# A change to a kernel

A Trainium2 kernel in raw Bass. Each change is traced through the code before it is run; then its result is given, and at the end why.

## The inputs

From the reference program:

~~~python
D_MODEL = 1024
BATCH = 1
SEQ = 256
DEPTH = 2
HEAD_DIM = 64
GROUP_W = D_MODEL // 4
MIX_W = 4 * GROUP_W
DIFF_HEADS = GROUP_W // HEAD_DIM
DIFF_QK_DIM = HEAD_DIM // 2
CONV_W = GROUP_W
CONV_KERNEL = 31
GMLP_HEADS = GROUP_W // HEAD_DIM
GMLP_W = GROUP_W
CHUNK = 128
FOX_HEADS = GROUP_W // HEAD_DIM
FOX_W = GROUP_W
D_FF = ((8 * D_MODEL // 3 + 127) // 128) * 128
Q_BLOCK = 128
N_MOD = 9
EPS = 1e-6
NEG_INF = -1e30
DIFF_Q0 = 0
DIFF_K0 = DIFF_Q0 + DIFF_HEADS * 2 * DIFF_QK_DIM
DIFF_V0 = DIFF_K0 + DIFF_HEADS * 2 * DIFF_QK_DIM
CONV0 = DIFF_V0 + DIFF_HEADS * HEAD_DIM
GMLP0 = CONV0 + 2 * CONV_W
FOX_Q0 = GMLP0 + 2 * GMLP_W
FOX_K0 = FOX_Q0 + FOX_W
FOX_V0 = FOX_K0 + FOX_W
FOX_F0 = FOX_V0 + FOX_W
IN_COLS = FOX_F0 + FOX_HEADS
HG_HEADS = 4
HG_DK = 128
HG_DV = 128
HG_WIDTH = HG_HEADS * HG_DK
HG_CHUNK = 64
AT_HEADS = 8
AT_KV_HEADS = 2
AT_HEAD_DIM = 64
AT_WIDTH = AT_HEADS * AT_HEAD_DIM
AT_KV_WIDTH = AT_KV_HEADS * AT_HEAD_DIM
WINDOW = 128
ATT_BLOCK = 128
def setup_inputs(seed=0):
    out = dict(first_inputs(seed))
    for name, value in second_inputs(seed + 1).items():
        if name != "x":
            out[name + "_2"] = value
    return out
def setup_inputs(seed=0):
    import zlib
    import numpy as np
    out = dict(_drawn_inputs(seed))
    spreads = {}
    factors = {'diff_qk_g': 5.321,
     'diff_out_g': 3.071,
     'conv_b': 4.621,
     'conv_norm_g': 3.65,
     'conv_norm_b': 8.0,
     'gmlp_norm_g': 7.01,
     'gmlp_norm_b': 8.0,
     'fox_qk_g': 8.0}
    for name, (base, spread) in spreads.items():
        noise = np.random.default_rng([zlib.crc32(name.encode()), seed]).standard_normal(out[name].shape)
        drawn = base * np.exp(spread * noise) if base else spread * noise
        out[name] = __import__('jax').numpy.asarray(drawn.astype(out[name].dtype))
    for name, factor in factors.items():
        out[name] = (out[name] * factor).astype(out[name].dtype)
    return out
~~~

## The kernel

This version passes the check below. Parts that the changes do not touch are left out, as marked.

~~~python
from contextlib import ExitStack
import concourse.bass as bass
from concourse import mybir
ALU = mybir.AluOpType
ACT = mybir.ActivationFunctionType
AX = mybir.AxisListType
F32 = mybir.dt.float32
F32R = mybir.dt.float32r
BF16 = mybir.dt.bfloat16
I32 = mybir.dt.int32
U8 = mybir.dt.uint8
P = 128
EPS = 1e-6
NEG = -1e30
GELU_A = 0.044715
GELU_B = -2.0 * 0.7978845608028654
LAM_INIT = (0.8 - 0.6, 0.8 - 0.6 * 0.7408182206817179)
MAGIC = 1597463007.0
# ... lines 19 to 24 stand in the diff
    def __call__(self, ins):
        ins.then_inc(self.sem, 1)
        self.k += 1
        self.eng.wait_ge(self.sem, self.k)
def program(nc, x, c, ada_w, ada_b, norm_g, ffn1_w_in, ffn1_w_out, ffn2_w_in, ffn2_w_out, w_in, w_out,
            diff_qk_g, diff_lambda, diff_out_g, conv_w, conv_b, conv_norm_g, conv_norm_b, gmlp_norm_g,
            gmlp_norm_b, gmlp_ws, gmlp_bs, fox_qk_g, fox_fb, norm_gains_2, w_ffn1_gate_2, w_ffn1_up_2,
            w_ffn1_down_2, w_in_2, hgrn_lower_bounds_2, hgrn_head_gain_2, attn_sinks_2, w_branch_hgrn_2,
            w_branch_attn_2, w_out_2, w_ffn2_gate_2, w_ffn2_up_2, w_ffn2_down_2, out):
    LAYERS, D, NADA = ada_w.shape
    S = x.shape[1]
    KC = D // P
    DFF = ffn1_w_out.shape[1]
    GROUPS = DFF // 256
    UNIT = 2048
    LOADED = 64
    CONVK = conv_w.shape[1]
# ... lines 42 to 45 left out
    with ExitStack() as ctx:
# ... lines 47 to 58 left out
        gain = sb("gain", [P, D])
# ... lines 60 to 63 left out
        rstat = sb("rstat", [P, 2, 4])
# ... lines 65 to 103 left out
        xs = u8[:, :].rearrange("p (a d) -> p a d", a=2)
        hid32 = u8[:, 0:512].rearrange("p (a f) -> p a f", a=2)
        prod = sq8[:, 0:512].rearrange("p (a f) -> p a f", a=2)
        rtmp = sq8[:, 0:1024].rearrange("p (f d) -> p f d", f=2)
        junk = sq8[:, 1024:2048].rearrange("p (f d) -> p f d", f=2)
        sig = sq8[:, 1536:2048].rearrange("p (a f) -> p a f", a=2)
# ... lines 110 to 164 left out
        ps = ctx.enter_context(nc.psum_tensor("ps", [P, 8, 512], F32))
        ACC, PVB, XT, HT, MB = 2, 5, 6, 6, 7
        def sem(name):
            return ctx.enter_context(nc.semaphore(name))
        raw_loaded = [sem(f"raw_loaded{i}") for i in range(3)]
        hi_done, lo_done, unit_used = sem("hi_done"), sem("lo_done"), sem("unit_used")
        x_loaded, c_loaded, out_stored = sem("x_loaded"), sem("c_loaded"), sem("out_stored")
        stage_loaded, smalls_loaded = sem("stage_loaded"), sem("smalls_loaded")
        ada0_loaded = [sem(f"ada0_loaded{i}") for i in range(6)]
        ada0_used = sem("ada0_used")
        adag_loaded, adag_used = sem("adag_loaded"), sem("adag_used")
        adam_loaded = [sem(f"adam_loaded{i}") for i in range(2)]
        adam_used = sem("adam_used")
        acc_zeroed, acc_init, accg_init = sem("acc_zeroed"), sem("acc_init"), sem("accg_init")
        mod_summed, mod_read = sem("mod_summed"), sem("mod_read")
        gate0_summed, gate0_read = sem("gate0_summed"), sem("gate0_read")
        gain_loaded, gate_loaded = sem("gain_loaded"), sem("gate_loaded")
        consts_ready, consts2_ready, dconsts_ready = sem("consts_ready"), sem("consts2_ready"), sem("dconsts_ready")
        ones_ready, bias_loaded = sem("ones_ready"), sem("bias_loaded")
        setup_turned, setup_kept = sem("setup_turned"), sem("setup_kept")
        cond_made, cond_turned, root0_made = sem("cond_made"), sem("cond_turned"), sem("root0_made")
        x0_made = [sem("x0_made0"), sem("x0_made1")]
        dve_step, pe_step, act_step, pool_step = sem("dve_step"), sem("pe_step"), sem("act_step"), sem("pool_step")
        sp_waited, pool_waited, dve_waited = sem("sp_waited"), sem("pool_waited"), sem("dve_waited")
# ... lines 189 to 195 stand in the diff
        tail_turned, tail_hidh, tail_hid = sem("tail_turned"), sem("tail_hidh"), sem("tail_hid")
        diag_ready, diag_used = sem("diag_ready"), sem("diag_used")
        ms_ready, y_ready = sem("ms_ready"), sem("y_ready")
        z_copied = [sem("z_copied0"), sem("z_copied1")]
        mix_names = ("convsig", "conv_in", "conv_done", "foxqk_sq", "foxqk_r", "foxqk", "diffqk_sq", "diffqk",
                     "fx", "fl", "foxcum", "scores", "scores_read", "nmax", "probs", "pnorm", "pturned", "pt",
                     "pv", "outh", "o", "gu_sq", "gu_t", "gu_e", "gu", "lnv", "lny", "gv", "gmix", "dout_sq",
                     "gmixed", "cmean", "cvar_sq", "cexp", "cy", "dout", "craw",
                     "sq", "lam", "sigm", "silu", "hz", "hz1", "hz2", "hz3", "hz4", "ld", "le", "lx", "lmm", "sunk", "esink",
                     "hpv", "hsq", "gates", "branch", "mixed", "mixh", "hcum", "taken", "hgs", "hfin", "att_read")
        s = {n: sem(n) for n in mix_names}
        def cols8(w, l, at, n=256):
            return w.rearrange("l (c p) n -> l p c n", p=P)[l, :, :, at:at + n]
        def half4(w, l, half, at):
            v = w.rearrange("l (h c p) n -> (l h) p c n", c=4, p=P)
            return v[2 * l + half:2 * l + half + 1, :, :, bass.ds(at, 256)].rearrange("l p c n -> p (l c) n")
# ... lines 212 to 295 left out
        def _(sp):
# ... lines 297 to 299 left out
            def load(L, k, pieces, i=0):
                sp.wait_ge(lo_done, L.unit(k, i) + 1)
                sp.sem_inc(sp_waited, 1)
# ... lines 303 to 329 left out
            for L in layers():
                for kind, j, k0 in parts(L.b):
                    n, l = L.sub(j), L.l
                    m = n + 1 if n < 5 else 0
                    if kind == "ffn":
# ... lines 335 to 345 left out
                        def tile_of(two, odd, t):
                            q = 3 * odd + t
                            sp.wait_ge(adam_used, 24 * (m - 1) + 6 * two + (q + 1))
                            sp.sem_inc(sp_waited, 1)
# ... lines 350 to 353 left out
                        def group(i, two=None, odd=0):
                            tiles = m and two is not None
# ... lines 356 to 362 left out
                            if n == 0 and two is None and i == 0:
# ... lines 364 to 366 left out
                            if n == 0 and two is not None:
                                sp.wait_ge(adag_used, 2 * two + (odd + 1))
                                sp.sem_inc(sp_waited, 1)
# ... lines 370 to 385 left out
                    def tiles(i):
                        for q in (2 * i - 6, 2 * i - 5):
                            if 0 <= q < 24:
                                sp.wait_ge(adam_used, 24 * (m - 1) + q + 1)
                                sp.sem_inc(sp_waited, 1)
# ... lines 391 to 422 left out
            for a in range(2):
                sp.wait_ge(h_ready, 4 * (SUBS - 1) + 2 * a + 2)
# ... lines 425 to 460 left out
        def _(pe):
# ... lines 462 to 486 left out
            for a in range(2):
                pe.wait_ge(xs_ready, 2 * a + 2)
                for kc in range(KC):
                    ins = pe.transpose(turned0(kc)[:, a * P:a * P + P], xs[:, a, kc * P:kc * P + P], ident[:, :])
# ... lines 491 to 497 left out
            def first_turn(L):
                pe.wait_ge(minus_ready, 1)
                for f in range(2):
# ... lines 501 to 503 left out
                    for hh in range(2):
                        pe.wait_ge(xh_ready, 2 * f + hh + 1)
                        for a in range(2):
                            for q in (2 * hh, 2 * hh + 1):
                                kc, tok = 4 * f + q, slice(a * P, a * P + P)
# ... lines 509 to 511 left out
                    for a in range(2):
                        for q in range(4):
                            kc, tok = 4 * f + q, slice(a * P, a * P + P)
# ... lines 515 to 543 left out
            def turn_x(n, a, f):
                pe.wait_ge(xs_ready, 4 * n + 2 * a + f + 1)
                if a:
                    pe.wait_ge(x_ready, 4 * n + f + 1)
                for q in range(4):
                    ins = pe.matmul(ps[:, XT + f, q * P:q * P + P],
                                    xs[:, a, 512 * f + q * P:512 * f + q * P + P], ident[:, :], is_transpose=True,
                                    start=(q == 0), stop=True, skip_group_check=True)
                ins.then_inc(xt_done, 1)
            def rest_x(n, a, f):
                pe.wait_ge(xh_ready, 4 * n + 2 * a + f + 1)
                pe.matmul(ps[:, XT + f, :], minus[:, :], xh[:, 4 * f:4 * f + 4, a * P:a * P + P], start=False, stop=True,
                          skip_group_check=True).then_inc(rest_done, 1)
            def ffn(L, n, j, k0):
                g0, h0, m = L.ffn(j) * GROUPS, L.ffn(j) * (GROUPS - 1), (n + 1 if n < 5 else 0)
                def gate_up(k, a, half):
                    wh, wl = as4(whi, k % 3), as4(wlo, k % 3)
                    t = slice(a * P, a * P + P)
# ... lines 562 to 566 left out
                def gate_up_first(k, a, half, part):
                    wh, wl = as4(whi, k % 3), as4(wlo, k % 3)
                    t = slice(a * P, a * P + P)
# ... lines 570 to 580 left out
                def turn_last(a):
                    pe.wait_ge(h32_ready, 2 * (g0 + GROUPS - 1) + a + 1)
                    for f in range(2):
                        ins = pe.transpose(ps[:, HT + a, f * P:f * P + P],
                                           hid32[:, a, f * P:f * P + P], ident[:, :])
                    ins.then_inc(tail_turned, 1)
                def turn_hid(g):
                    pe.wait_ge(h32_ready, 2 * (g0 + g) + 2)
                    for f in range(2):
                        for a in range(2):
                            ins = pe.transpose(ps[:, HT, f * S + a * P:f * S + a * P + P],
                                               hid32[:, a, f * P:f * P + P], ident[:, :])
                    ins.then_inc(ht_done, 1)
                def down(k, a, fs=(0, 1), last=False):
                    wh, wl = as2(whi, k % 3), as2(wlo, k % 3)
                    t = slice(a * P, a * P + P)
# ... lines 597 to 599 left out
                            ah, al = lasth[:, 2 * a + f, :], lastl[:, 2 * a + f, :]
                        for b in range(2):
                            ins = tok3(ps[:, ACC + 2 * a + b, :], ah, al,
                                       wh[:, f, 512 * b:512 * b + 512], wl[:, f, 512 * b:512 * b + 512],
                                       skip_group_check=True)
                    return ins
                def zero_sums():
                    for b in range(4):
                        pe.matmul(ps[:, ACC + b, :], zerow[:, :], zerow[:, 0:1].to_broadcast([P, 512]), start=True,
                                  stop=True, skip_group_check=True)
                if n:
                    turn_x(n, 0, 0)
                    split_ready(L, k0)
                    gate_up_first(k0, 0, 0, 0)
                    turn_x(n, 0, 1)
                    gate_up_first(k0, 0, 0, 1)
                    split_ready(L, k0 + 1)
                    gate_up_first(k0 + 1, 0, 1, 0)
                    gate_up_first(k0 + 1, 0, 1, 1).then_inc(gu_ready, 1)
                    turn_x(n, 1, 0)
                    zero_sums()
                    gate_up_first(k0, 1, 0, 0)
                    turn_x(n, 1, 1)
                    gate_up_first(k0, 1, 0, 1).then_inc(unit_used, 1)
                    gate_up_first(k0 + 1, 1, 1, 0)
                    gate_up_first(k0 + 1, 1, 1, 1).then_inc(unit_used, 1)
                else:
                    first_turn(L)
                    zero_sums()
                def group(i, k, g, sums=None, last=False):
                    if not isinstance(i, int):
                        k, g = k0, i
                    ki = 0 if isinstance(i, int) else i
                    between = sums or (lambda q: None)
                    split_ready(L, k + 2, ki)
                    pe.wait_ge(h32_ready, 2 * (g0 + g) + 1)
                    gate_up(k + 2, 0, 0)
                    between(0)
                    pe.wait_ge(h32_ready, 2 * (g0 + g) + 2)
                    gate_up(k + 2, 1, 0).then_inc(unit_used, 1)
                    between(1)
                    turn_hid(g)
                    split_ready(L, k + 3, ki)
# ... lines 643 to 692 left out
            def scores(L, st, q, k, base, width, gates=False):
# ... lines 694 to 700 left out
                for r0 in sorted({base(h)[0] for h in range(4)}):
                    if last is not None:
# ... lines 703 to 784 left out
            def mix1(L, n, j, k0):
# ... lines 786 to 825 left out
                def branch(q, order):
                    wh, wl = as4(whi, (at + q) % 3), as4(wlo, (at + q) % 3)
                    split_ready(L, at + q)
                    for r, kcs in order:
                        for kc in kcs:
                            if q >= 2:
                                ah, al = xh[:, kc, :], xl[:, kc, :]
                            elif kc < 2:
# ... lines 834 to 841 left out
                def project(u, a):
# ... lines 843 to 846 left out
                    t = slice(a * P, a * P + P)
# ... lines 848 to 902 left out
            def mix0(L, n, j, k0):
# ... lines 904 to 928 left out
                def project(e, a):
# ... lines 930 to 932 left out
                    t = slice(a * P, a * P + P)
# ... lines 934 to 1005 left out
        def _(act):
# ... lines 1007 to 1010 left out
            act.activation(csig[0:KC, :], craw[0:KC, :], ACT.Sigmoid).then_inc(act_setup, 1)
# ... lines 1012 to 1019 left out
                ins.then_inc(setup_kept, 1)
            def setup_exps():
                act.wait_ge(s["lam"], 1)
                act.activation(lamb[:, 4:8], lamb[:, 0:4], ACT.Exp)
                act.activation(lbt[:, 2:4, :], lbt[:, 0:2, :], ACT.Exp).then_inc(act_setup, 1)
            def setup_log():
                act.wait_ge(s["lam"], 2)
                act.activation(lbt[:, 5, :], lbt[:, 4, :], ACT.Ln).then_inc(act_setup, 1)
            def hi(L, k, i=0):
                act.wait_ge(raw_loaded[k % 3], LOADED * L.turn(k, i) + LOADED)
                act.wait_ge(unit_used, L.unit(k, i) + 1)
                if L.b == 0 and unit_form(L, k) == "F":
                    act.activation(as8(whi, k % 3)[:, :, 0:4], as8(raw, k % 3)[:, :, 0:4],
                                   ACT.Copy).then_inc(hi_done, 1)
                else:
                    act.activation(whi[:, k % 3, :], raw[:, k % 3, :], ACT.Copy).then_inc(hi_done, 1)
            def used(L, k, i=0):
# ... lines 1037 to 1042 stand in the diff
                if f == 0:
                    acc_ready(act, n, a)
                if a:
                    act.wait_ge(ysq_ready, 4 * (n - 6) + f + 1)
                    if n < SUBS - 1:
                        act.wait_ge(sq_ready, 4 * (n + 1) + f + 1)
                act.activation(junk[:, f, :], ps[:, ACC + 2 * a + f, :], ACT.Square, scale=scale,
                               accum_out=psq[:, 2 * a + f:2 * a + f + 1]).then_inc(ysq_ready, 1)
            def upper_x(n, a, f):
                act.wait_ge(xt_done, 4 * n + 2 * a + f + 1)
                act.activation(xh[:, 4 * f:4 * f + 4, a * P:a * P + P],
                               ps[:, XT + f, :].rearrange("p (c t) -> p c t", c=4), ACT.Copy).then_inc(xh_ready, 1)
            def lower_x(n, a, f):
                act.wait_ge(rest_done, 4 * (n - 1) + 2 * a + f + 1)
                act.activation(xl[:, 4 * f:4 * f + 4, a * P:a * P + P],
                               ps[:, XT + f, :].rearrange("p (c t) -> p c t", c=4), ACT.Copy).then_inc(x_ready, 1)
            def boundary(n, L, k0):
                post = n - 1 if n > 6 else None
                scale = 1.0 / 32 if (n - 1) % 3 == 1 else 1.0 / 16
                if post is not None:
                    post_square(post, 0, 0, scale)
                    post_square(post, 0, 1, scale)
                if n == SUBS:
# ... lines 1066 to 1071 stand in the diff
                    post_square(post, 1, 0, scale)
                    post_square(post, 1, 1, scale)
                hi(L, k0 + 1)
                upper_x(n, 0, 0)
                if PARTS[n % 3] == "mix":
                    upper_x(n, 0, 1)
                    lower_x(n, 0, 0)
# ... lines 1079 to 1096 stand in the diff
                    upper_x(n, 1, 1)
                    lower_x(n, 1, 0)
                else:
                    lower_x(n, 1, 0)
                    upper_x(n, 1, 1)
                lower_x(n, 1, 1)
            def first():
                act.wait_ge(x_loaded, 16)
                for a in range(2):
                    for f in range(2):
                        if a:
                            act.wait_ge(sq_ready, f + 1)
                        act.activation(junk[:, f, :], h[:, a, 512 * f:512 * f + 512], ACT.Square, scale=1.0 / 32,
                                       accum_out=ssq[:, 2 * a + f:2 * a + f + 1]).then_inc(sq_ready, 1)
                L = layers()[0]
                hi(L, 0)
                act.wait_ge(root0_made, 1)
                for a in range(2):
                    act.activation(xs[:, a, :], h[:, a, :], ACT.Copy, scale=rstat[:, a, 1:2]).then_inc(xs_ready, 2)
                def rounded(f):
                    for hh in range(2):
                        act.wait_ge(x0_made[f], hh + 1)
                        c = slice(2 * hh, 2 * hh + 2)
# ... lines 1120 to 1123 left out
                for q in range(4):
                    ins = act.activation(x0[:, q, :], ps[:, 2 + q // 2, (q % 2) * S:(q % 2) * S + S], ACT.Identity,
                                         bias=mod0[:, 0, 0, q:q + 1], scale=mod0[:, 0, 1, q:q + 1])
# ... lines 1127 to 1130 left out
                rounded(1)
            def summed(m, q):
                act.wait_ge(mod_summed, SUMS[m] + q + 1)
                if q < 2:
                    act.activation(shift[:, 512 * q:512 * q + 512], ps[:, sumb(m), :], ACT.Copy).then_inc(mod_read, 1)
                else:
                    act.activation(gate[:, m % 2, 512 * (q - 4):512 * (q - 4) + 512], ps[:, sumb(m), :], ACT.Copy,
                                   scale=1.0 if m % 3 == 1 else 0.5).then_inc(mod_read, 1)
            def gate0(q):
                act.wait_ge(gate0_summed, q + 1)
                act.activation(gate[:, 0, 512 * q:512 * q + 512], ps[:, MB, :], ACT.Copy,
                               scale=0.5).then_inc(gate0_read, 1)
            def ffn(L, n, j, k0):
                g0, h0, m = L.ffn(j) * GROUPS, L.ffn(j) * (GROUPS - 1), (n + 1 if n < 5 else 0)
                def sigmoid(g, a, k=0, i=0):
                    if a:
# ... lines 1147 to 1153 stand in the diff
                                   ACT.Copy).then_inc(hidh_ready, 1)
                def upper_last(a):
                    act.wait_ge(tail_turned, 2 * L.ffn(j) + a + 1)
                    act.activation(lasth[:, 2 * a:2 * a + 2, :],
                                   ps[:, HT + a, 0:S].rearrange("p (c t) -> p c t", c=2),
                                   ACT.Copy).then_inc(tail_hidh, 1)
                if n == 0:
                    hi(L, k0 + 2)
                sigmoid(0, 0)
                sigmoid(0, 1, k0 + 1)
                hi(L, k0 + 3)
                with act.Fori(0, GROUPS - 3) as i:
                    hi(L, k0 + 4, i)
                    upper(i)
                    hi(L, k0 + 5, i)
                    sigmoid(i + 1, 0)
# ... lines 1170 to 1204 left out
                if n < SUBS - 1:
                    hi(L, k + 9)
                upper_last(1)
            def rs(st, e, y, ms):
                act.wait_ge(ms_ready, e + 1)
                st(act.activation(y, ms, ACT.Ln, bias=epsc[:, 0:1]))
                act.activation(y, y, ACT.Exp, scale=-0.5).then_inc(y_ready, 1)
# ... lines 1212 to 1230 left out
            def mix1(L, n, j, k0):
# ... lines 1232 to 1236 left out
                def decay(n):
# ... lines 1238 to 1240 left out
                    act.activation(e[:, :, 0:b], e[:, :, 0:b], ACT.Exp, scale=-1.0)
# ... lines 1242 to 1260 left out
                st(act.activation(u8h[0], u8h[0], ACT.Exp, scale=-1.0))
# ... lines 1262 to 1271 left out
                st(act.activation(sq8h[0], sq8h[0], ACT.Exp, scale=-1.0))
# ... lines 1273 to 1275 left out
                act.activation(sq8h[1], HQ[:, :, :].rearrange("p h t -> p (h t)"), ACT.Sigmoid).then_inc(s["sigm"], 1)
# ... lines 1277 to 1311 left out
                act.activation(u8h[0], HG[:, :, :].rearrange("p h t -> p (h t)"), ACT.Sigmoid).then_inc(s["sigm"], 1)
                copied(L, 14)
                gb = GA[:, 8:16, :].rearrange("p c t -> p (c t)")
                act.activation(gb, gb, ACT.Sigmoid).then_inc(s["gates"], 1)
# ... lines 1316 to 1333 left out
                act.activation(ga, ga, ACT.Sigmoid).then_inc(s["gates"], 1)
# ... lines 1335 to 1344 left out
            def mix0(L, n, j, k0):
# ... lines 1346 to 1358 left out
                act.activation(zt["cg"], zt["cg"], ACT.Sigmoid, scale=-GELU_B).then_inc(s["gu_e"], 1)
# ... lines 1360 to 1364 left out
                st(act.activation(w, w, ACT.Exp, scale=-1.0))
# ... lines 1366 to 1378 left out
                copy(7, ACT.Sigmoid)
# ... lines 1380 to 1397 left out
                act.activation(zt["dq"], zt["dq"], ACT.Sigmoid, scale=-GELU_B).then_inc(s["gu_e"], 1)
# ... lines 1399 to 1414 left out
                act.activation(zt["cg"], zt["ca"], ACT.Square, scale=2.0).then_inc(s["sq"], 1)
# ... lines 1416 to 1422 left out
                act.activation(zt["cg"], zt["ca"], ACT.Sigmoid).then_inc(s["cexp"], 1)
# ... lines 1424 to 1435 left out
            boundary(SUBS, None, 0)
        @block.vector
        def _(dve):
            tt, ts, stt = dve.tensor_tensor, dve.tensor_scalar, dve.scalar_tensor_tensor
# ... lines 1440 to 1456 left out
            def root(w, low, high, eps):
                m, y, t = w[:, 0:1], w[:, 1:2], w[:, 2:3]
                st(stt(m, low, eps, high, ALU.add, ALU.add))
                ts(y.bitcast(I32), m.bitcast(I32), -0.5, MAGIC, ALU.mult, ALU.add)
                st(ts(w[:, 3:4], m, -0.5, None, ALU.mult))
                for _ in range(3):
                    st(stt(t, y, y, w[:, 3:4], ALU.mult, ALU.mult))
                    st(stt(y, t, 1.5, y, ALU.add, ALU.mult))
                return y
            dve.wait_ge(consts_ready, 1)
            ts(minus[:, :], ident[:, :], -1.0, None, ALU.mult).then_inc(minus_ready, 1)
            def ada_first(i):
# ... lines 1469 to 1475 left out
                stt(o, adaf[:, i % 6], condT[:, 0, k:k + 1], o, ALU.mult, ALU.add).then_inc(ada0_used, 1)
            def first_roots():
                dve.wait_ge(sq_ready, 4)
                m, y, u, half = (rstat[:, :, i] for i in range(4))
                two = ssq[:, :].rearrange("p (a f) -> p a f", a=2)
                st(stt(m, two[:, :, 0], EPS, two[:, :, 1], ALU.add, ALU.add))
                ts(y.bitcast(I32), m.bitcast(I32), -0.5, MAGIC, ALU.mult, ALU.add)
                st(ts(half, m, -0.5, None, ALU.mult))
                for _ in range(3):
                    st(tt(u, y, y, ALU.mult))
                    st(tt(u, u, half, ALU.mult))
                    st(stt(y, u, 1.5, y, ALU.add, ALU.mult))
                dve.sem_inc(root0_made, 1)
            def mod_columns(f):
                dve.wait_ge(mod_summed, 2 * f + 2)
                stt(mod0[:, f, 1, :], ps[:, 6 + f, 4:8], 1.0, condT[:, 1, 4 * f:4 * f + 4], ALU.add, ALU.mult)
                dve.tensor_copy(mod0[:, f, 0, :], ps[:, 6 + f, 0:4]).then_inc(mod_read, 2)
            def rest_first(f):
                for hh in range(2):
                    dve.wait_ge(xh_ready, 2 * f + hh + 1)
                    o = slice(4 * f + 2 * hh, 4 * f + 2 * hh + 2)
# ... lines 1497 to 1539 left out
            def level_masks(part):
# ... lines 1541 to 1549 left out
                for n in ((1,), (2, 3, 4), (5, 6, 7))[part]:
                    b = 1 << (n - 1)
                    st(ts(ge, xf, float(b), None, ALU.is_ge))
                    st(stt(hmask[:, n, :], xf, float(2 * b), ge, ALU.is_lt, ALU.mult))
            def lo(L, k, i=0):
                dve.wait_ge(hi_done, L.unit(k, i) + 1)
                if L.b == 0 and unit_form(L, k) == "F":
                    a = [as8(t, k % 3)[:, :, 0:4] for t in (wlo, raw, whi)]
                else:
                    a = [t[:, k % 3, :] for t in (wlo, raw, whi)]
                tt(a[0], a[1], a[2].bitcast(F32), ALU.subtract).then_inc(lo_done, 1)
            def used(L, k, i=0):
                dve.wait_ge(unit_used, L.unit(k, i) + 4)
            def newton(st, e, ms, y, t, r):
                dve.wait_ge(y_ready, e + 1)
                st(tt(t, y, y, ALU.mult))
                st(stt(t, ms, EPS, t, ALU.add, ALU.mult))
                st(ts(t, t, -0.5, 1.5, ALU.mult, ALU.add))
                st(tt(r, y, t, ALU.mult))
            def residual(n, a, f):
                if f == 0:
                    acc_ready(dve, n, a)
                o = ps[:, accb(n, a) + f, :]
                d = h[:, a, 512 * f:512 * f + 512]
                st(tt(rtmp[:, f, :], o, gate[:, n % 2, 512 * f:512 * f + 512], ALU.mult))
                tt(d, d, rtmp[:, f, :], ALU.add).then_inc(h_ready, 1)
            def post_scaled(n, a, f):
                dve.wait_ge(ysq_ready, 4 * (n - 6) + 2 * a + f + 1)
                if a:
                    dve.wait_ge(h_ready, 4 * n + f + 1)
                st(tt(rtmp[:, f, :], ps[:, ACC + 2 * a + f, :], gate[:, n % 2, 512 * f:512 * f + 512], ALU.mult))
            def post_root(n, a):
                return root(pstat[:, a, :], psq[:, 2 * a:2 * a + 1], psq[:, 2 * a + 1:2 * a + 2],
                            EPS if n % 3 == 1 else 4 * EPS)
            def post_residual(n, a, f, y):
                d = h[:, a, 512 * f:512 * f + 512]
                stt(d, rtmp[:, f, :], y, d, ALU.mult, ALU.add).then_inc(h_ready, 1)
            def finish(n, a):
                if n < 6:
                    residual(n, a, 0)
                    residual(n, a, 1)
                else:
                    post_scaled(n, a, 0)
                    post_scaled(n, a, 1)
                    y = post_root(n, a)
                    post_residual(n, a, 0, y)
                    post_residual(n, a, 1, y)
            def norm_root(n, a):
                dve.wait_ge(sq_ready, 4 * n + 2 * a + 2)
                root(rstat[:, a, :], ssq[:, 2 * a:2 * a + 1], ssq[:, 2 * a + 1:2 * a + 2], EPS)
            def gained(n, a, f):
                c = slice(512 * f, 512 * f + 512)
                return tt(xs[:, a, c], h[:, a, c], gain[:, c], ALU.mult)
            def scale_x(n, a, f):
                o = xs[:, a, 512 * f:512 * f + 512]
                c = slice(512 * f, 512 * f + 512)
                r = rstat[:, a, 1:2]
                if n < 6:
                    if f:
                        st(gained(n, a, f))
                    stt(o, o, r, shift[:, c], ALU.mult, ALU.add).then_inc(xs_ready, 1)
# ... lines 1611 to 1617 stand in the diff
                    return
                if n < 6:
                    dve.wait_ge(mod_read, SUMS[n] + 6)
                    gained(n, 0, 0)
                else:
                    dve.wait_ge(gate_loaded, 16 * (n - 5))
                norm_root(n, 0)
                scale_x(n, 0, 0)
                scale_x(n, 0, 1)
                lo(L, k0 + 1)
                finish(n - 1, 1)
                if n < 6:
                    gained(n, 1, 0)
                norm_root(n, 1)
                scale_x(n, 1, 0)
                scale_x(n, 1, 1)
            def summed(m, q):
                dve.wait_ge(mod_summed, SUMS[m] + q + 1)
                if q == 2:
                    dve.wait_ge(gain_loaded, 16 * m)
                c = slice(512 * (q - 2), 512 * (q - 2) + 512)
                stt(gain[:, c], ps[:, sumb(m), :], 1.0, gain[:, c], ALU.add, ALU.mult).then_inc(mod_read, 1)
# ... lines 1640 to 1647 left out
                dve.wait_ge(lo_done, 5)
                rest_first(1)
            def ada(m, q, two=0):
                at, k = q % 2, 2 * two + q // 3
                dve.wait_ge(adam_loaded[at], (16 * (12 * (m - 1) + q // 2 + 1)) + 48 * two)
                if q == 0:
                    dve.wait_ge(acc_init, 16 * m)
                dve.wait_ge(adam_used, 24 * (m - 1) + 6 * two + (q + 2))
                seg = acc[:, 1024 * (q % 3):1024 * (q % 3) + 1024]
                scalar = condT[:, 0, bass.ds(k, 1)]
                stt(seg, adam[:, at, :], scalar, seg, ALU.mult, ALU.add).then_inc(adam_used, 1)
            def ada_gate(k):
                dve.wait_ge(adag_loaded, 16 * k + 16)
                dve.wait_ge(accg_init, 16)
                dve.wait_ge(adag_used, k + 1)
                stt(accg, adag, condT[:, 0, bass.ds(k, 1)], accg, ALU.mult, ALU.add).then_inc(adag_used, 1)
# ... lines 1664 to 1673 stand in the diff
                       hidh[:, :, :].bitcast(F32).rearrange("p f t -> p (f t)"), ALU.subtract).then_inc(hid_ready, 1)
                def lower_last(a):
                    dve.wait_ge(tail_hidh, 2 * L.ffn(j) + a + 1)
                    c = slice(2 * a, 2 * a + 2)
                    tt(lastl[:, c, :], ps[:, HT + a, 0:S].rearrange("p (c t) -> p c t", c=2),
# ... lines 1679 to 1684 stand in the diff
                    tiles = m and two is not None
                    lo(L, k0 + 4, i)
                    if tiles:
                        ada(m, 3 * odd, two)
                    lower(i)
                    lo(L, k0 + 5, i)
                    product(i + 1, 0)
                    if tiles:
                        ada(m, 3 * odd + 1, two)
                    product(i + 1, 1)
                    if tiles:
                        ada(m, 3 * odd + 2, two)
                    lo(L, k0 + 6, i)
                    if n == 0 and two is not None:
                        ada_gate(2 * two + odd)
                if m:
# ... lines 1701 to 1736 left out
                if n < SUBS - 1:
# ... lines 1738 to 1745 left out
            def logits(L, st, a, tile, mask, scale, g=None):
                dve.wait_ge(s["scores"], seq(L, ROUNDS, a + 1))
                stt(tile[:, :, 0:P], sc0, scale, mask[:, 0:P].unsqueeze(1).to_broadcast([P, 4, P]), ALU.mult, ALU.add)
                stt(tile[:, :, P:3 * P], sc1, scale, mask[:, P:3 * P].unsqueeze(1).to_broadcast([P, 4, 2 * P]),
                    ALU.mult, ALU.add).then_inc(s["scores_read"], 1)
                dve.wait_ge(s["scores_read"], seq(L, ROUNDS, a + 1))
                if g is not None:
                    for h in range(4):
                        ins = stt(tile[:, h, :], dist[:, :], -(2.0 ** -(4 * g + h + 1)), tile[:, h, :], ALU.mult, ALU.add)
# ... lines 1755 to 1757 left out
                if g is not None:
# ... lines 1759 to 1763 left out
            def sums_of(L, st, a, g=None):
                dve.wait_ge(s["probs"], seq(L, ROUNDS, a + 1))
                if g is not None:
# ... lines 1767 to 1776 left out
            def take(L, n):
# ... lines 1778 to 1781 left out
                else:
                    dve.sem_inc(dve_waited, 1)
                    dve.copy_predicated(AT[:, 0:8, :], hmask[:, n:n + 1, :].to_broadcast([P, 8, P]),
                                        stat2.rearrange("p (a t) -> p a t", a=8)).then_inc(s["taken"], 1)
            def mix1(L, n, j, k0):
# ... lines 1787 to 1826 left out
                def mixed(half):
                    c = 4 - 4 * half
                    for p in range(2):
                        dve.wait_ge(s["mixh"], 4 * l + 2 * half + p + 1)
                        o = slice(c + 2 * p, c + 2 * p + 2)
# ... lines 1832 to 1841 left out
                st(stt(u8h[1], hf, 0.0, u8h[0], ALU.min, ALU.subtract))
                tt(u8h[0], u8h[1], hf, ALU.subtract).then_inc(s["hz1"], 1)
                dve.wait_ge(s["hz1"], l + 1)
                for h in range(4):
                    seg = slice(h * S, h * S + S)
# ... lines 1847 to 1854 left out
                for b in range(8):
                    seg = slice((b % 2) * P, (b % 2) * P + P)
                    dve.tensor_tensor_scan(HC[:, b // 2, seg], ones_row[:, :], HF[:, b // 2, seg], 0.0, ALU.mult, ALU.add)
                dve.wait_ge(s["hz2"], l + 1)
                dve.sem_inc(dve_waited, 1)
# ... lines 1860 to 1916 left out
                st(stt(hf, hf, prm[:, HGN + l:HGN + l + 1], root_r, ALU.mult, ALU.mult))
# ... lines 1918 to 1933 left out
            def mix0(L, n, j, k0):
# ... lines 1935 to 1943 left out
                def head_norm(e, y, gains, names, done):
                    newton(st, L.event(e), stat2, y, u8h[1], u8h[0])
                    for i, name in enumerate(names):
                        ins = stt(zt[name], zt[name], gains[:, 2 * l + i:2 * l + i + 1], u8[:, 512 * i:512 * i + 512],
# ... lines 1948 to 1962 left out
                dve.sem_inc(dve_waited, 1)
# ... lines 1964 to 1970 left out
                for _ in range(3):
                    st(tt(tmp, y, y, ALU.mult))
                    st(tt(tmp, tmp, half, ALU.mult))
                    st(stt(y, tmp, 1.5, y, ALU.add, ALU.mult))
# ... lines 1975 to 1986 left out
                st(stt(f, f, 0.0, w, ALU.min, ALU.subtract))
# ... lines 1988 to 2039 left out
                stt(s0f[:, 1024:1536], ps[:, 7, :], dog[:, l:l + 1], s0f[:, 512:1024], ALU.mult,
# ... lines 2041 to 2051 left out
                stt(ca2, mean, -4.0, ca2, ALU.mult, ALU.add).then_inc(s["craw"], 1)
# ... lines 2053 to 2073 left out
            boundary(SUBS, None, 0)
        @block.gpsimd
        def _(pool):
            st = Steps(pool, pool_step)
            def until(sem_, value):
                pool.wait_ge(sem_, value)
                pool.sem_inc(pool_waited, 1)
# ... lines 2081 to 2093 left out
            for k in range(2):
                until(lo_done, 3 + k)
                until(hi_done, k + 1)
# ... lines 2097 to 2103 left out
            def next_gain(n):
                until(xs_ready, 4 * n + 4)
# ... lines 2106 to 2108 left out
                pool.dma_start(gain[:, :], src.rearrange("o d -> (o d)").partition_broadcast(P)
                               ).then_inc(gain_loaded, 16)
                if b:
                    pool.dma_start(gate[:, m % 2, :],
                                   norm_gains_2[l, 2 * j + 1:2 * j + 2].rearrange("o d -> (o d)").partition_broadcast(P)
                                   ).then_inc(gate_loaded, 16)
            def diagonals(l):
                for d in range(TAPS):
                    ch, tap = divmod(d, CONVK)
                    if d >= RING:
                        pool.wait_ge(diag_used, TAPS * l + d - (RING - 1))
                    w = prm[:, CW + 62 * l + 2 * tap + ch:CW + 1 + 62 * l + 2 * tap + ch]
                    pool.tensor_scalar(diag[d % RING], ident[:, :], w, 0.0, ALU.mult, ALU.add).then_inc(diag_ready, 1)
            def late_consts():
                st(pool.memset(wmask[:, :], 0.0))
                for at in (0, 2 * P):
                    st(pool.affine_select(out=wmask[:, at:at + P], in_=wmask[:, at:at + P], compare_op=ALU.is_ge,
                                          fill=NEG, base=0, pattern=[[-1, P]], channel_multiplier=1))
                st(pool.affine_select(out=wmask[:, P:2 * P], in_=wmask[:, P:2 * P], compare_op=ALU.is_gt, fill=NEG,
                                      base=0, pattern=[[1, P]], channel_multiplier=-1))
                st(pool.iota(iot2[:, 0:P], pattern=[[-1, P]], base=0, channel_multiplier=1))
                st(pool.iota(iot2[:, P:3 * P], pattern=[[-1, 2 * P]], base=P, channel_multiplier=1))
                st(pool.tensor_copy(dist[:, :], iot2[:, 0:3 * P]))
# ... lines 2132 to 2140 stand in the diff
                if n == 5:
                    late_consts()
_INS = ["x", "c", "ada_w", "ada_b", "norm_g", "ffn1_w_in", "ffn1_w_out", "ffn2_w_in", "ffn2_w_out", "w_in", "w_out",
        "diff_qk_g", "diff_lambda", "diff_out_g", "conv_w", "conv_b", "conv_norm_g", "conv_norm_b", "gmlp_norm_g",
        "gmlp_norm_b", "gmlp_ws", "gmlp_bs", "fox_qk_g", "fox_fb", "norm_gains_2", "w_ffn1_gate_2", "w_ffn1_up_2",
        "w_ffn1_down_2", "w_in_2", "hgrn_lower_bounds_2", "hgrn_head_gain_2", "attn_sinks_2", "w_branch_hgrn_2",
        "w_branch_attn_2", "w_out_2", "w_ffn2_gate_2", "w_ffn2_up_2", "w_ffn2_down_2"]
def kernel(**inputs):
    import numpy as _np
    import concourse.bacc as _bacc
    from concourse import mybir as _mybir
    from concourse.bass_utils import run_bass_kernel_spmd as _run
    nc = _bacc.Bacc("TRN2", target_bir_lowering=False, num_devices=1)
    arrays, args = {}, []
    for name in _INS:
        a = _np.ascontiguousarray(inputs[name])
        arrays[f"in_{name}_dram"] = a
# ... lines 2158 to 2163 left out
~~~

## The check

Each version is built for the chip and then run in the instruction-level simulator with its race detector on. The run must end, and the outputs must be finite and agree with the reference within bounds. A version can fail by a data race, a semaphore race, a deadlock, NaN or inf, wrong values, a read of memory that it has not written, or a refusal by the build. The simulator fills memory that was never written with NaN and refuses most reads of bytes that still belong to an earlier tile.

## Change 1, to the kernel above

~~~diff
--- before.py
+++ after.py
@@ -19,6 +19,7 @@
 PARTS = ("ffn", "mix", "ffn")
 SUBS = 12
 EVENTS = (4, 1)
+LAZY = (6, 8, 9, 11)
 class Steps:
     def __init__(self, eng, sem):
         self.eng, self.sem, self.k = eng, sem, 0
@@ -189,7 +190,7 @@
         act_setup = sem("act_setup")
         acc_done, h_ready, sq_ready, ysq_ready = sem("acc_done"), sem("h_ready"), sem("sq_ready"), sem("ysq_ready")
         xs_ready, xt_done, xh_ready, x_ready = sem("xs_ready"), sem("xt_done"), sem("xh_ready"), sem("x_ready")
-        rest_done, minus_ready = sem("rest_done"), sem("minus_ready")
+        rest_done, minus_ready, r_ready = sem("rest_done"), sem("minus_ready"), sem("r_ready")
         gu_ready, sig_ready = sem("gu_ready"), sem("sig_ready")
         prod_ready, h32_ready = sem("prod_ready"), sem("h32_ready")
         ht_done, hidh_ready, hid_ready = sem("ht_done"), sem("hidh_ready"), sem("hid_ready")
@@ -1037,6 +1038,8 @@
                 act.wait_ge(unit_used, L.unit(k, i) + 4)
             def square(n, a, f):
                 act.wait_ge(h_ready, 4 * (n - 1) + 2 * a + f + 1)
+                if a and n in LAZY:
+                    act.wait_ge(sq_ready, 4 * n + f + 1)
                 act.activation(junk[:, f, :], h[:, a, 512 * f:512 * f + 512], ACT.Square, scale=1.0 / 32,
                                accum_out=ssq[:, 2 * a + f:2 * a + f + 1]).then_inc(sq_ready, 1)
             def post_square(n, a, f, scale):
@@ -1066,6 +1069,29 @@
                     post_square(post, 1, 0, scale)
                     post_square(post, 1, 1, scale)
                     return
+                if n in LAZY:
+                    if post is None:
+                        square(n, 0, 0)
+                    hi(L, k0 + 1)
+                    if post is not None:
+                        square(n, 0, 0)
+                    upper_x(n, 0, 0)
+                    if post is not None:
+                        post_square(post, 1, 0, scale)
+                    lower_x(n, 0, 0)
+                    square(n, 0, 1)
+                    if post is not None:
+                        post_square(post, 1, 1, scale)
+                    upper_x(n, 0, 1)
+                    lower_x(n, 0, 1)
+                    hi(L, k0 + 2)
+                    upper_x(n, 1, 0)
+                    square(n, 1, 0)
+                    lower_x(n, 1, 0)
+                    square(n, 1, 1)
+                    upper_x(n, 1, 1)
+                    lower_x(n, 1, 1)
+                    return
                 square(n, 0, 0)
                 square(n, 0, 1)
                 if post is not None:
@@ -1079,18 +1105,12 @@
                     lower_x(n, 0, 1)
                     square(n, 1, 0)
                     square(n, 1, 1)
-                elif post is None:
+                else:
                     lower_x(n, 0, 0)
                     square(n, 1, 0)
                     upper_x(n, 0, 1)
                     square(n, 1, 1)
                     lower_x(n, 0, 1)
-                else:
-                    lower_x(n, 0, 0)
-                    upper_x(n, 0, 1)
-                    square(n, 1, 0)
-                    lower_x(n, 0, 1)
-                    square(n, 1, 1)
                 hi(L, k0 + 2)
                 upper_x(n, 1, 0)
                 if PARTS[n % 3] == "mix":
@@ -1147,7 +1167,13 @@
                         act.wait_ge(unit_used, L.unit(k, i) + 4)
                     else:
                         act.wait_ge(gu_ready, g0 + g + 1)
-                    act.activation(sig[:, a, :], ps[:, a, 0:256], ACT.Sigmoid).then_inc(sig_ready, 1)
+                    if n not in LAZY:
+                        act.activation(sig[:, a, :], ps[:, a, 0:256], ACT.Sigmoid).then_inc(sig_ready, 1)
+                        return
+                    if isinstance(g, int) and g == 0:
+                        act.wait_ge(r_ready, 2 * LAZY.index(n) + a + 1)
+                    act.activation(sig[:, a, :], ps[:, a, 0:256], ACT.Sigmoid,
+                                   scale=rstat[:, a, 1:2]).then_inc(sig_ready, 1)
                 def upper(g):
                     act.wait_ge(ht_done, h0 + g + 1)
                     act.activation(hidh[:, :, :].rearrange("p f t -> p (f t)"), ps[:, HT, :],
@@ -1611,7 +1637,32 @@
                 else:
                     dve.wait_ge(gain_loaded, 16 * n)
                     stt(o, h[:, a, c], r, gain[:, c], ALU.mult, ALU.mult).then_inc(xs_ready, 1)
+            def lazy_boundary(n, L, k0):
+                dve.wait_ge(gate_loaded, 16 * (n - 5))
+                dve.wait_ge(gain_loaded, 16 * n)
+                for a in range(2):
+                    if n > 6:
+                        post_scaled(n - 1, a, 0)
+                        post_scaled(n - 1, a, 1)
+                        y = post_root(n - 1, a)
+                    for f in range(2):
+                        if n > 6:
+                            post_residual(n - 1, a, f, y)
+                        else:
+                            residual(n - 1, a, f)
+                        if a == 0:
+                            dve.wait_ge(h_ready, 4 * (n - 1) + f + 1)
+                            gained(n, 0, f).then_inc(xs_ready, 1)
+                    if a == 0:
+                        lo(L, k0 + 1)
+                token_root(n, 0)
+            def token_root(n, a):
+                norm_root(n, a)
+                dve.sem_inc(r_ready, 1)
             def boundary(n, L, k0):
+                if n in LAZY:
+                    lazy_boundary(n, L, k0)
+                    return
                 finish(n - 1, 0)
                 if n == SUBS:
                     finish(n - 1, 1)
@@ -1664,10 +1715,19 @@
             def ffn(L, n, j, k0):
                 g0, h0, m = L.ffn(j) * GROUPS, L.ffn(j) * (GROUPS - 1), (n + 1 if n < 5 else 0)
                 def product(g, a):
+                    r = rstat[:, a, 1:2]
                     dve.wait_ge(sig_ready, 2 * (g0 + g) + (a + 1))
-                    tt(prod[:, a, :], ps[:, a, 0:256], sig[:, a, :], ALU.mult).then_inc(prod_ready, 1)
+                    if n in LAZY:
+                        ins = stt(prod[:, a, :], ps[:, a, 0:256], r, sig[:, a, :], ALU.mult, ALU.mult)
+                    else:
+                        ins = tt(prod[:, a, :], ps[:, a, 0:256], sig[:, a, :], ALU.mult)
+                    ins.then_inc(prod_ready, 1)
                     dve.wait_ge(prod_ready, 2 * (g0 + g) + (a + 1))
-                    tt(hid32[:, a, :], prod[:, a, :], ps[:, a, 256:512], ALU.mult).then_inc(h32_ready, 1)
+                    if n in LAZY:
+                        ins = stt(hid32[:, a, :], prod[:, a, :], r, ps[:, a, 256:512], ALU.mult, ALU.mult)
+                    else:
+                        ins = tt(hid32[:, a, :], prod[:, a, :], ps[:, a, 256:512], ALU.mult)
+                    ins.then_inc(h32_ready, 1)
                 def lower(g):
                     dve.wait_ge(hidh_ready, h0 + g + 1)
                     tt(hidl[:, :, :].rearrange("p f t -> p (f t)"), ps[:, HT, :],
@@ -1679,6 +1739,8 @@
                        lasth[:, c, :].bitcast(F32), ALU.subtract).then_inc(tail_hid, 1)
                 lo(L, k0 + 2)
                 product(0, 0)
+                if n in LAZY:
+                    token_root(n, 1)
                 product(0, 1)
                 lo(L, k0 + 3)
                 def group(i, two=None, odd=0):
@@ -2132,9 +2194,20 @@
                 st(pool.iota(iot2[:, 0:P], pattern=[[0, P]], base=0, channel_multiplier=1))
                 st(pool.iota(iot2[:, P:2 * P], pattern=[[1, P]], base=0, channel_multiplier=0))
                 pool.drain().then_inc(consts2_ready, 1)
-            for n in range(SUBS - 1):
+            def gained(n):
+                until(gain_loaded, 16 * n)
+                until(xs_ready, 4 * n + 2)
+                for f in range(2):
+                    until(h_ready, 4 * (n - 1) + 2 + f + 1)
+                    c = slice(512 * f, 512 * f + 512)
+                    pool.tensor_tensor(xs[:, 1, c], h[:, 1, c], gain[:, c], ALU.mult).then_inc(xs_ready, 1)
+            for n in range(SUBS):
                 if n < 5:
                     start_sums(n)
+                if n in LAZY:
+                    gained(n)
+                if n == SUBS - 1:
+                    break
                 next_gain(n)
                 if n in (1, 4):
                     diagonals(n // 3)
~~~

### Trace

1. The diff, hunk by hunk.
 - `LAZY = (6, 8, 9, 11)` names the ffn subs of the second half. A semaphore `r_ready` is added.
 - ACT `square` gains a `sq_ready` wait for a=1. ACT `boundary` gains a lazy order of `hi`, squares, `upper_x` and `lower_x` (junk, ssq, xh, xl, banks 4 to 7). The old post-ffn order goes.
 - ACT `sigmoid` takes `scale=rstat[:, a, 1:2]`, after an `r_ready` wait at g=0.
 - DVE gains `lazy_boundary` and `token_root`. It writes xs for a=0 only.
 - DVE `product` multiplies by r twice, through `scalar_tensor_tensor`.
 - Pool gains `gained(n)`, which writes xs[:, 1]. Its loop now runs to 11 and breaks before `next_gain(11)`.

2. Is the arithmetic kept? xs is now h·gain with no root. Gate and up are linear in it, so the row factor r can come later. The sigmoid sees r·g, `prod` is g·r·sig, and `hid32` is prod·r·u. This equals silu(rg)·(ru), so the values agree.

3. Are the operands legal? `stt(prod..., ps[:, a, 0:256], r, sig...)` has one PSUM tensor, and `stt(hid32..., prod, r, ps...)` has one. The Trainium skill's PSUM page allows VectorE at most one PSUM tensor input and does not count pointer scalars. The Pool multiply touches only SBUF (h, gain, xs).

4. `r_ready` counts 2 per lazy sub. For n=6, sigmoid(0,0) waits for 1, which `token_root(6, 0)` gives after `sq_ready` 26. Sigmoid(0,1) waits for 2, which is given after product(0,0). That product needs only sigmoid(0,0), so there is no cycle. For n=11 the waits are 7 and 8. `root` ends in `st`, so the standalone increment follows finished writes.

5. Is `xs_ready` still ordered? DVE makes 4n+1 and 4n+2, and Pool waits for 4n+2 before making 4n+3 and 4n+4. The two engines' increments cannot swap. `next_gain(n)` waits for 4n+4, so gain is not reloaded under Pool's reads. At n=11 the gain comes from `next_gain(10)`, giving 176 = 16·11.

6. Can the new ACT order deadlock, at n=8? ACT runs post_square(7,0,0), post_square(7,0,1), `hi`, square(8,0,0), upper_x(8,0,0), post_square(7,1,0), lower_x(8,0,0), square(8,0,1) and post_square(7,1,1). DVE's a=0 half needs only the first two. Its `lo(L, k0 + 1)` needs the `hi`, and its a=1 half needs the later two. upper_x(8,0,0) needs xs_ready 33, given in DVE's a=0 half. `post_square(7,1,f)` waits for `sq_ready` 32+f+1, and square(8,0,f), which gives it, stands before it. No cycle appears in the printed lines; the interior of `gate_up_first` is left out.

7. Junk and rtmp. square(n,1,f) waits for square(n,0,f) by `sq_ready`, and for the post_square through `h_ready`, since `post_scaled` waits for `ysq_ready`. The rtmp rewrite for a=1 follows DVE's own `h_ready` waits of a=0. Sig overlaps junk[:, 1], but lower_x(n,1,1) waits on a chain that starts at upper_x(n,1,1), which is issued after the last square on ACT's FIFO queue.

8. xs[:, 1] was last read by PE's transposes of an earlier sub or used inside a mix. Pool starts after DVE's `h_ready` of n-1, which follows `acc_done` of that sub. The hid32 bytes lie in xs[:, 0], and DVE waits for `tail_hidh` before rewriting them.

9. What did the old a=1 `xs_ready` stand for on PE? After `turn_x(n, 1, 0)` PE runs `zero_sums()`, four `start=True` matmuls into banks ACC+0 to ACC+3, that is 2 to 5. No wait stands between. The old DVE ran all of `finish(n - 1, 1)` before `scale_x(n, 1, 0)`, so xs_ready 4n+3 meant that banks 4 and 5 had been read.

10. For n=8, 9 and 11 the new lines keep that. `post_scaled(n - 1, a, 0)` and `post_scaled(n - 1, a, 1)` both precede either `post_residual`, so h_ready 4(n-1)+3 covers both DVE reads, and the ACT reads through `ysq_ready`.

11. For n=6 the branch is `residual(n - 1, a, f)`. Trip a=1, f=0 reads bank 4 into rtmp and brings h_ready to 4·5+3 = 23. Trip a=1, f=1 then reads `ps[:, accb(5, 1) + 1, :]`. The definition of `accb` is left out, but sub 5 is an ffn whose `down` writes `ps[:, ACC + 2 * a + b, :]`, so this is bank 5. h_ready becomes 24 only after it.

12. Pool's f=0 trip waits `until(h_ready, 4 * (n - 1) + 2 + f + 1)` = 23, writes xs[:, 1, 0:512] and makes xs_ready 27. PE's `turn_x(6, 1, 0)` asks for xs_ready 27 and x_ready 25, then runs `zero_sums()`, including bank 5. Does anything earlier on PE imply h_ready 24? The split of k0+1 implies only `lo(L, k0 + 1)`, which DVE issues before residual(5,1,0). x_ready 26 needs square(6,0,1), which needs h_ready 22. Sq_ready 28 needs 24, but only later ACT work waits behind it. No printed line orders DVE's bank 5 read before PE's bank 5 write.

13. The Trainium skill's PSUM page says that TensorE writing a bank while VectorE reads it in one quadrant is a collision, and nothing arbitrates. In time the Pool multiply and transposes probably leave DVE room to finish, but that is duration and not an order.

14. Weighing. Arithmetic, counters and the remaining buffers close. One fault stands, at the boundary into sub 6: the split of xs readiness by f lets PE clear bank 5 with DVE's last residual read unordered. It is present on every schedule as a missing order, and a detector that goes by order should report it. Values would likely be right otherwise. The forecast is a data race on PSUM bank 5.

Verdict before the run: it fails with a data race (chance of passing: 21 in 100).

### Result

The version failed with a data race.

~~~text
PsumBankConflict: PSUM bank conflict (core 0): PE WRITE(ps) and the earlier DVE READ(ps) both use PSUM bank 5, partitions 0-31, and nothing orders them: the earlier instruction is DVE instruction #964 and engine PE is only synchronized with DVE instructions through #963.
Prior Instruction I-13046 : DVE TensorTensor out=[dt.float32@sq8_set+512:[[2048, 128], [1, 512]]] in=[dt.float32@ps_set+2560:[[4096, 128], [1, 512]], dt.float32@gate_set+1536:[[2048, 128], [1, 512]]] op=AluOpType.mult  update:S[dve_step]++1
Current Instruction I-4955 :  PE Matmult out=[dt.float32@ps_set+2560:[[4096, 128], [1, 512]]] in=[dt.bfloat16@zerow_set:[[128, 128], [0, 512]], dt.bfloat16@zerow_set:[[128, 128], [1, 128]]] start_tensor_calc=True stop_tensor_calc=True tile_size=(128, 128) tile_position=(0, 0) 
~~~

## Trying a fix

Steps 11 and 12 found this fault: DVE instruction #964 is `residual(5, 1, 1)` reading bank 5, and PE's write is a `zero_sums()` matmul. Pool's f=0 threshold, 23, carries PE only through #963; both Pool trips need h_ready 24, which is 4·n.

~~~diff
--- before.py
+++ after.py
@@ -2198,6 +2198,6 @@
                 until(gain_loaded, 16 * n)
                 until(xs_ready, 4 * n + 2)
+                until(h_ready, 4 * n)
                 for f in range(2):
-                    until(h_ready, 4 * (n - 1) + 2 + f + 1)
                     c = slice(512 * f, 512 * f + 512)
                     pool.tensor_tensor(xs[:, 1, c], h[:, 1, c], gain[:, c], ALU.mult).then_inc(xs_ready, 1)
~~~

Pool's first `xs_ready` increment now follows h_ready 24, so `zero_sums()` follows DVE's last read of bank 5. DVE's remaining a=1 work needs nothing from Pool, and the ACT squares that it needs stand before `upper_x(n, 1, 0)`, so no cycle appears. The xs_ready counts stay the same. The remaining risk is a second fault, hidden so far, in the reordered ACT buffers or in left-out PE lines; a pass is more likely than not. Chance of passing: 75 in 100.

The patched version passed the check.

The run confirms that the race is gone in the simulator; the patched version was not run on a chip. The patch cures the fault but adds more order than needed: at n=8, 9 and 11 step 10 already covered the reads, and Pool's first multiply can no longer overlap the last residual. That DVE's remaining a=1 work needs nothing from Pool holds inside `lazy_boundary` only: `token_root(n, 1)` needs squares that ACT issues after `upper_x(n, 1, 0)`, which follows Pool's first multiply.

## Why change 1 failed

The deciding rule comes from the message, which asks for an order between accesses of two engines to one PSUM bank, and from the Trainium skill's PSUM page: TensorE and VectorE in one bank and quadrant at once collide, and nothing arbitrates. Before the change, `finish(n - 1, 1)` before `scale_x(n, 1, 0)` protected these lines. On a chip, harm needs PE's write to overlap DVE's read or to come before it. Pool's multiply and the transposes may outlast the read, so that is unclear and not run.

The trace in hindsight. Steps 11 and 12 decided it. Both hold, except that step 12's "only later ACT work waits behind it" leaves out DVE's `token_root(6, 1)`, which also waits for sq_ready 28; by the message, PE had not waited for that either. The message settles the left-out `accb`: the operand at +2560 is bank 5 (5·512). It also settles the left-out interior of `gate_up_first`, as far as that might have ordered PE behind the read, since PE is synchronized only through #963. Step 6 rested on that same interior for the absence of a cycle, and step 8 on the left-out `acc_ready`; the patched version clears both in the simulator only. Step 13's remark that DVE probably finishes in time is a guess that no run shows. The runs showed no second fault.

To carry over. When a change splits a producer's ready counts into finer pieces or moves them to another engine, check each consumer that used the old count as proof of something else, here that PSUM banks 4 and 5 had been read before `zero_sums()`.
